# A change to a kernel

A Trainium2 kernel in raw Bass. Each change is traced through the code before it is run; then its result is given, and at the end why.

## The inputs

From the reference program:

~~~python
D_MODEL = 2048
BATCH = 1
SEQ = 256
DEPTH = 2
N_MIXERS = 2
N_ATTN_LAYERS = (DEPTH + 1) // 2
N_SSM_LAYERS = DEPTH // 2
N_HEADS = 16
HEAD_DIM = D_MODEL // N_HEADS
DILATED_GROUPS = ((128, 1), (512, 4), (2048, 16))
N_DGROUPS = len(DILATED_GROUPS)
ATTN_BLOCK = 128
QK_COLS = N_DGROUPS * N_HEADS * HEAD_DIM
V_COLS = N_HEADS * HEAD_DIM
ATTN_IN_COLS = 2 * QK_COLS + V_COLS
SSM_GROUP = 16
SSM_NGROUPS = D_MODEL // SSM_GROUP
SSM_STATE = 64
STEP_MIN = 0.001
STEP_MAX = 0.1
D_FF = 5632
CONV_W = 3
EPS = 1e-6
kernel_name = "hybrid_dilated_attn_s5_convffn_adaln"
~~~

The reference program's inputs, by name, type and shape:

~~~text
x: float32 [1, 256, 2048]
c: float32 [1, 2048]
ada_w: float32 [2, 2048, 12288]
ada_b: float32 [2, 12288]
norm1_g: float32 [2, 2048]
norm2_g: float32 [2, 2048]
attn_w_in: float32 [1, 2048, 14336]
attn_w_out: float32 [1, 2048, 2048]
ssm_w_in: float32 [1, 2048, 2048]
ssm_log_step: float32 [1, 128]
ssm_a_re: float32 [1, 128, 64]
ssm_a_im: float32 [1, 128, 64]
ssm_b_re: float32 [1, 128, 64, 16]
ssm_b_im: float32 [1, 128, 64, 16]
ssm_c_re: float32 [1, 128, 16, 64]
ssm_c_im: float32 [1, 128, 16, 64]
ssm_d: float32 [1, 2048]
ssm_w_gate: float32 [1, 2048, 2048]
ssm_w_out: float32 [1, 2048, 2048]
ffn_w_up: float32 [2, 2048, 11264]
ffn_conv_w: float32 [2, 3, 11264]
ffn_conv_b: float32 [2, 11264]
ffn_w_down: float32 [2, 5632, 2048]
final_norm_g: float32 [2048]
~~~

## The kernel

This version passes the check below. Parts that the changes do not touch are left out, as marked.

~~~python
import functools
import math
from contextlib import ExitStack
import numpy as np
import concourse.bass as bass
from concourse import mybir
F32 = mybir.dt.float32
F32R = mybir.dt.float32r
I32 = mybir.dt.int32
ALU = mybir.AluOpType
ACT = mybir.ActivationFunctionType
AX = mybir.AxisListType
P = 128
D = 2048
T = 256
KT = D // P
HEADS = 16
GROUPS = ((128, 1), (512, 4), (2048, 16))
NG = len(GROUPS)
# ... lines 20 to 22 left out
HALF = FB // 2
EPS = 1e-6
SG, SC, SP_ = 128, 16, 64
TILES = SG * SP_ // P
# ... lines 27 to 29 left out
LAG = 4
RAW = 8
S5_RAW = 4
MODW = 1024
FIRST_PARTS = (0, 2, 1, 3)
EARLY, EARLY_ALONE = 9, 10
MODB = MODW // P
# ... lines 37 to 39 left out
CHUNK = 4
NCH = T // CHUNK
# ... lines 42 to 60 left out
def plan():
# ... lines 62 to 65 left out
    def add(name, count, nblocks, parts, ring=RAW, ada=None, halves=False, sum_due=None, take_due=None):
        nonlocal base, blocks, last_ring
        pieces = [(b, *p) for b in range(nblocks) for p in parts]
        if halves:
            pieces = [(n * nblocks + b, k0, nk, True) for n, (k0, nk, _) in enumerate(parts) for b in range(nblocks)]
# ... lines 71 to 136 left out
def build(nc, a, out):
    st = plan()
    ctx = ExitStack()
    with ctx:
        def sb(name, shape, dt=F32):
            return ctx.enter_context(nc.sbuf_tensor(name, [P, *shape], dt))
        def bank(name, shape):
            return ctx.enter_context(nc.psum_tensor(name, [P, *shape], F32))
        def sem(name):
            return ctx.enter_context(nc.semaphore(name))
        with nc.sbuf_tensor("before", [P, 2 * HALF * T + 2 * KT * T], F32) as before:
            pass
        a_hl, h_hl = sb("a_hl", [HALF, 2, T], F32R), sb("h_hl", [KT, 2, T], F32R)
        a_hi, a_lo, h_hi, h_lo = a_hl[:, :, 0], a_hl[:, :, 1], h_hl[:, :, 0], h_hl[:, :, 1]
        w_hi, w_lo = sb("w_hi", [LAG, PIECE * P], F32R), sb("w_lo", [LAG, PIECE * P], F32R)
        x = sb("x", [KT, T])
        raw = sb("raw", [RAW, PIECE * P])
        ada = sb("ada", [ADA, MODW])
        acc = sb("acc", [MODW])
        work = sb("work", [6016])
        ident = sb("ident", [P])
        mean_w = sb("mean_w", [P])
        meansq, root, rstd, newton = (sb("meansq", [2])[:], sb("root", [2])[:], sb("rstd", [2])[:],
                                      sb("newton", [2])[:])
        primer = sb("primer", [1])
        square = sb("square", [T])
        sumsq = sb("sumsq", [T])
        last_square = sb("last_square", [T])
        mod = sb("mod", [2, 12 * MODB])
        mod_b = sb("mod_b", [2, 12 * MODB])
        gains = sb("gains", [5, KT])
        hscale = sb("hscale", [KT])
# ... lines 169 to 174 stand in the diff
        power = sb("power", [TILES, 3, 2])
        not_first, own = sb("not_first", [NCH]), sb("own", [8])
        zero = sb("zero", [1])
        def cut(region, offset, *shape):
            n = int(np.prod(shape))
            v = region[:, offset:offset + n]
            if len(shape) == 2:
                v = v.rearrange("p (a b) -> p a b", a=shape[0])
            if len(shape) == 3:
                v = v.rearrange("p (a b c) -> p a b c", a=shape[0], b=shape[1])
            if len(shape) == 5:
                v = v.rearrange("p (a b c d e) -> p a b c d e", a=shape[0], b=shape[1], c=shape[2], d=shape[3])
            if len(shape) == 4:
                v = v.rearrange("p (a b c d) -> p a b c d", a=shape[0], b=shape[1], c=shape[2])
            return v, offset + n
        raw_flat = raw[:, :, :].rearrange("p a b -> p (a b)")
        a_flat = before[:, 0:2 * HALF * T]
# ... lines 192 to 198 stand in the diff
        lam_t, o = cut(a_flat, o, 4, 2, SP_)
        t4a, o = cut(a_flat, o, TILES, 4)
        t4b, o = cut(a_flat, o, TILES, 4)
        prep, o = cut(a_flat, o, 14, TILES)
        acc_spare = raw[:, RAW - 1, :]
        t16a, _ = cut(raw_flat, (RAW - 1) * MODW, TILES, SC)
        t16b, _ = cut(raw_flat, (RAW - 2) * MODW, TILES, SC)
        early = [cut(h_flat, (KT + 4 * n) * T, MODW)[0] for n in range(4)]
        early += [cut(a_flat, 0, MODW)[0]] + [ada[:, n, :] for n in range(ADA)]
        partial = [cut(work, o, T)[0] for o in (3584, 3840, 4096, 4352, 4608, 4864, 3072, 5120, 5376, 2048, 2304, 2560,
                                                2816, 5632)]
        hf, o = cut(work, 0, 8, T)
        normed, _ = cut(work, 0, KT, T)
        qk, o = cut(work, 0, 2, 6, T)
        v_t, o = cut(work, o, T)
        v_sb, o = cut(work, o, 2, P)
        rel, o = cut(work, o, NG, T)
        s0, o = cut(work, o, NG, P)
        s1, o = cut(work, o, NG, T)
        p_t, o = cut(work, o, 3 * P)
        taps, o = cut(work, 2048, FB, 2, 3)
        tap_b, o = cut(work, o, FB, 2)
        conv, o = cut(work, 2400, 2, 2, T)
        whole, _ = cut(work, 5472, 2, T)
        silu, o = cut(work, o, 2, T)
        gated, o = cut(work, o, 2, T)
        ef_in, o = cut(work, 0, 2, 4, 8, 8)
# ... lines 226 to 233 left out
        bp_a, o = cut(work, 4448, 4, 2, SP_)
        bp_b, o = cut(work, o, 4, 2, SP_)
        bp_o, _ = cut(ada[:, :, :].rearrange("p a b -> p (a b)"), 3072, 2, 4, 2, SP_)
        ada_flat = ada[:, :, :].rearrange("p a b -> p (a b)")
        u, o = cut(ada_flat, 0, 4, CHUNK, NCH)
        bp, o = cut(ada_flat, o, 2, 4, 2, SP_)
        kd, o = cut(ada_flat, o, 2, CHUNK, 8, SC)
        bst, o = cut(ada_flat, o, 2, 4, 2, 2 * SC)
        magt, o = cut(ada_flat, o, 2, 4, NCH)
        raw_up = raw_flat[:, S5_RAW * PIECE * P:]
        tab, o = cut(raw_up, 0, 2, 4, 2, NCH)
        cp, o = cut(raw_up, o, 2, 4, 5, 2 * SC)
        xst, o = cut(raw_up, o, 2, 2, 4, NCH)
        u_rows, o = cut(raw_up, o, 2, 4, NCH)
        turn_a, o = cut(work, 0, 2, 4, NCH)
        turn_b, o = cut(work, o, 2, 4, NCH)
        zin, o = cut(work, o, 2, 4, NCH)
        z, o = cut(work, o, 2, 4, NCH)
        c_wide, o = cut(work, 2400, 2, 4, CHUNK * 2, 2 * SC)
        ypre, _ = cut(acc[:, :], 0, 2, T)
        geluo, _ = cut(acc[:, :], 512, 2, T)
        gfull, o = cut(work, 0, 2, T)
        sig, o = cut(work, o, 2, T)
        gmul, o = cut(work, o, 2, T)
        proj = [bank("proj0", [512]), bank("proj1", [512])]
        ps1 = bank("ps1", [1024])
        ps0 = bank("ps0", [512])
        pturn = bank("pturn", [512])
# ... lines 262 to 268 stand in the diff
        k_ps = [pmisc[:, 0:CHUNK * SC], pout[:, 0:CHUNK * SC]]
        y_ps = [ps0, pturn]
        lam_ps = pmisc[:, :].rearrange("p (h g s) -> p h g s", h=4, g=2)
        ef_d = nc.dram_tensor("ef_d", [KT, P, 256], F32, kind="Internal").ap()
        cw_d = nc.dram_tensor("cw_d", [KT, P, 4 * 2 * SC], F32, kind="Internal").ap()
        lam_d = nc.dram_tensor("lam_d", [2, KT, CHUNK * 512], F32, kind="Internal").ap()
        lamr_d = nc.dram_tensor("lamr_d", [KT, 2, SC, CHUNK * 512], F32, kind="Internal").ap()
        tab_d = nc.dram_tensor("tab_d", [KT, P, 512], F32, kind="Internal").ap()
        cp_d = nc.dram_tensor("cp_d", [KT, P, 640], F32, kind="Internal").ap()
        bp_d = nc.dram_tensor("bp_d", [KT, P, 512], F32, kind="Internal").ap()
        u_d = nc.dram_tensor("u_d", [KT, P * T], F32, kind="Internal").ap()
        consts_in, ones_ready = sem("consts_in"), sem("ones_ready")
        x_in, root_ready = sem("x_in"), sem("root_ready")
        raw_in = [sem(f"raw_in{s}") for s in range(RAW)]
        ada_in = [sem(f"ada_in{s}") for s in range(ADA)]
        hi_ready, lo_ready, piece_done, block_out = sem("hi_ready"), sem("lo_ready"), sem("piece_done"), sem("block_out")
        cs_ready = sem("cs_ready")
        ada_summed, ada_used = sem("ada_summed"), sem("ada_used")
        mod_summed, mod_ready = sem("mod_summed"), sem("mod_ready")
        prep_link, prep_done = sem("prep_link"), sem("prep_done")
        ef_out, cw_out = sem("ef_out"), sem("cw_out")
        lam_made, lam_turned, lam_copied, lam_out, lamr_out = (
            sem("lam_made"), sem("lam_turned"), sem("lam_copied"), sem("lam_out"), sem("lamr_out"))
        scale_made, c_in, prep_in, first_link = sem("scale_made"), sem("c_in"), sem("prep_in"), sem("first_link")
        early_in = [sem(f"early_in{s}") for s in range(EARLY)]
        first_in = [sem(f"first_in{s}") for s in range(ADA)]
        early_added, early_summed = sem("early_added"), sem("early_summed")
        first_sq, first_sum, coef_made = sem("first_sq"), sem("first_sum"), sem("coef_made")
# ... lines 297 to 364 left out
        def _(sp):
            sp.dma_start(cs[:], a["c"]).then_inc(c_in, 16)
            def early_piece(e):
                slot, _, behind = early_place(e)
# ... lines 369 to 372 left out
            def first_weights(j):
                s = st["qkv0"]
                sp.wait_ge(ada_summed, 21 + j)
                blk, k0, nk, _ = s.pieces[j]
                sp.dma_start(raw[:, j % s.ring, 0:nk * P], a["w_in"][blk // 7, blk % 7][:, k0 * P:(k0 + nk) * P]).then_inc(
                    raw_in[j % s.ring], 16)
            for n in range(2 * KT):
                place, landed_, _, behind = first_place(n)
                wait(sp, ada_summed, behind)
                sp.dma_start(place, a["ada_w"][0, n % KT, FIRST_PARTS[n // KT]]).then_inc(landed_, 16)
# ... lines 383 to 390 left out
            def weights(name, src, done=0):
                s = st[name]
                def load(i, j):
                    blk, k0, nk, _ = s.pieces[j]
# ... lines 395 to 419 left out
                d = a["w_down"][layer]
                for half, h in enumerate("ab"):
                    u0 = 22 * half
                    n = st[f"up{layer}{h}"]
                    pairs = n.blocks // 2
                    weights(f"up{layer}{h}", lambda i, b: w[u0 + pairs * i + b // 2, b % 2])
                    done = u0 + pairs * n.count
                    weights(f"up{layer}{h}_end", lambda i, b: w[done + b // 2, b % 2])
                    weights(f"down{layer}{h}", lambda i, b: d[half, i * st[f"down{layer}{h}"].blocks + b])
            weights("qkv0", lambda i, b: a["w_in"][b % 14 // 7, b % 7], done=2)
            weights("qkv1", lambda i, b: a["w_in"][2 + b // 7, b % 7])
            weights("qkv", lambda i, b: a["w_in"][2 * i + 4 + b // 7, b % 7])
            weights("attn_out", lambda i, b: a["w_out"][b])
            ffn(0)
            weights("ssm_in", lambda i, b: a["ssm_w_in"][b])
            weights("gate", lambda i, b: a["ssm_w_gate"][b])
            weights("ssm_out", lambda i, b: a["ssm_w_out"][b])
            ffn(1)
            for q in range(4):
                sp.wait_ge(out_ready, 4 * q + 4)
                sp.dma_start(out[:, 4 * q:4 * q + 4, :], normed[:, 4 * q:4 * q + 4, :]).then_inc(out_done, 16)
            sp.wait_ge(out_done, 64)
        @block.scalar
        def _(act):
            act.dma_start(prep[:, 0:3, :], a["ssm_p"]).then_inc(prep_in, 16)
            act.wait_ge(c_in, 16)
            act.wait_ge(ones_ready, 1)
# ... lines 447 to 453 stand in the diff
            for k in range(KT):
                nc.scalar.activation(squares[:, k, :], x[:, k, :], ACT.Square).then_inc(first_sq, 1)
            act.wait_ge(consts_in, 16 * 9)
            def high(s):
                def f(i, j):
                    _, _, nk, _ = s.pieces[j]
                    act.wait_ge(raw_in[j % s.ring], s.landed(i, j))
                    wait(act, piece_done, s.number(i, j) - LAG + 1)
                    nc.scalar.activation(w_hi[:, j % LAG, 0:nk * P], raw[:, j % s.ring, 0:nk * P],
                                         ACT.Copy).then_inc(hi_ready, 1)
                return f
            def split_first(name, over):
                for j in range(HI_FIRST):
                    high(st[name])(0, j)
                    for f in over.pop(j, ()):
                        f()
                for due in sorted(over):
                    for f in over[due]:
                        f()
            def take_root(number):
                nc.scalar.activation(primer[:], ones[:, 0:1], ACT.Sqrt)
                act.wait_ge(norm_link, 5 * number + 1)
                nc.scalar.activation(root, meansq, ACT.Sqrt).then_inc(root_ready, 1)
            def norm(number, layer, shift, k0=0, nk=KT, root_taken=False, following=None):
                if number and not root_taken:
                    take_root(number)
                for k in range(k0, k0 + nk):
                    if following and k == 11:
                        high(st[following])(0, HI_FIRST)
                    act.wait_ge(norm_full, KT * number + k + 1)
                    nc.scalar.activation(h_hi[:, k, :], hf[:, k % 8, :], ACT.Identity,
                                         bias=mod[:, layer, shift + k:shift + k + 1], scale=1.0).then_inc(norm_hi, 1)
            def block_ready(s, i, b):
# ... lines 487 to 503 left out
            def spread_lam(g):
                def f(i):
                    act.wait_ge(lam_out, 32)
                    act.dma_start(lamr_d[:, g], lam_d[g].unsqueeze(1).broadcast_to([KT, SC, CHUNK * 512])).then_inc(lamr_out, 16)
# ... lines 508 to 517 left out
            def evacuate(s, i0, hl, m):
                def f(i):
# ... lines 520 to 529 left out
                    if s.wide:
                        nc.scalar.activation(dst, proj[(7 * hl + m) % 2][:, T:2 * T], ACT.Copy).then_inc(q_tail, 1)
                        return
                    nc.scalar.activation(dst, proj[(7 * hl + m) % 2][:, 0:T], ACT.Copy).then_inc(block_out, 1)
                return f
            def hold(b):
                def f(i):
                    block_ready(st["qkv0"], i, b)
                    nc.scalar.activation(partial[b], proj[b % 2][:, 0:T], ACT.Copy).then_inc(block_out, 1)
# ... lines 539 to 652 left out
            def up(name, layer, carry):
# ... lines 654 to 656 left out
                def tail(pl, side):
                    def f(i):
# ... lines 659 to 661 left out
                        nc.scalar.activation(whole[:, side, :], proj[side][:, T:2 * T], ACT.Copy).then_inc(up_tail, 1)
                    return f
                def tap2(pl, side):
                    def f(i):
# ... lines 666 to 672 left out
                        nc.scalar.activation(conv[:, pl % 2, side, :], whole[:, side, :] if s.wide else proj[side][:, 0:T],
# ... lines 674 to 743 left out
            def take_u(n):
                def f(i):
                    block_ready(s5, i, n)
                    wait(act, ypre_done, n - 3)
                    nc.scalar.activation(u[:, n % 4], proj[n % 2][:, 0:T].rearrange("p (a j) -> p j a", j=CHUNK),
# ... lines 749 to 759 left out
            def widen_c(n):
                def f(i):
# ... lines 762 to 764 left out
                    for g in range(2):
                        rows = slice(g * SP_, (g + 1) * SP_)
                        ins = nc.scalar.activation(
                            c_wide[rows, n % 2, :, :, g * SC:(g + 1) * SC],
                            cp[rows, n % 2, :, 1:5, :].rearrange("p q k (r o) -> p q (k r) o", r=2), ACT.Copy)
                    ins.then_inc(cw_made, 1)
# ... lines 771 to 793 left out
            def gate(b):
                def f(i):
# ... lines 796 to 798 left out
                    nc.scalar.activation(sig[:, b % 2, :], proj[b % 2][:, 0:T], ACT.Sigmoid).then_inc(block_out, 1)
# ... lines 800 to 816 left out
        def _(dve):
            V = nc.vector
            links = [0]
            def link(ins):
                links[0] += 1
                ins.then_inc(prep_link, 1)
# ... lines 823 to 837 left out
            def add_piece(v, slot, k, done):
                c = cs[:, k:k + 1]
# ... lines 840 to 845 left out
            def early_add(e):
                k = e % KT
                v, c = (acc[:], acc_late)[e // KT], cs[:, k:k + 1]
                slot, use, _ = early_place(e)
# ... lines 850 to 856 left out
            def take_early(n):
                part = FIRST_PARTS[2 + n]
                cols = slice(part * MODB, (part + 1) * MODB)
# ... lines 860 to 864 left out
                V.tensor_scalar(meansq, mean_ps, EPS, None, ALU.add).then_inc(norm_link, 1)
                dve.wait_ge(root_ready, number + 1)
                V.reciprocal(rstd, root).then_inc(norm_link, 1)
                dve.wait_ge(norm_link, base + 2)
                V.tensor_tensor(newton, rstd, rstd, ALU.mult).then_inc(norm_link, 1)
                dve.wait_ge(norm_link, base + 3)
                V.scalar_tensor_tensor(out=newton, in0=newton, scalar=-0.5, in1=meansq, op0=ALU.mult,
                                       op1=ALU.mult).then_inc(norm_link, 1)
                dve.wait_ge(norm_link, base + 4)
                V.scalar_tensor_tensor(out=rstd, in0=newton, scalar=1.5, in1=rstd, op0=ALU.add,
                                       op1=ALU.mult).then_inc(norm_link, 1)
            def tiles(number, mod_layer, shift, k0, nk):
                dve.wait_ge(rstd_out, number + 1)
                def low_part(k):
                    dve.wait_ge(norm_hi, KT * number + k + 1)
                    V.scalar_tensor_tensor(out=h_lo[:, k, :], in0=hf[:, k % 8, :],
                                           scalar=mod[:, mod_layer, shift + k:shift + k + 1],
                                           in1=h_hi[:, k, :].bitcast(F32), op0=ALU.add, op1=ALU.subtract).then_inc(norm_lo, 1)
                for k in range(k0, k0 + nk):
                    if k >= 8:
                        dve.wait_ge(norm_lo, KT * number + k - 7)
                    V.scalar_tensor_tensor(out=hf[:, k % 8, :], in0=x[:, k, :], scalar=hscale[:, k:k + 1], in1=rstd_ps,
                                           op0=ALU.mult, op1=ALU.mult).then_inc(norm_full, 1)
                    if k >= k0 + 2:
                        low_part(k - 2)
                low_part(k0 + nk - 2)
                low_part(k0 + nk - 1)
            def take_first(q):
# ... lines 893 to 904 stand in the diff
                dve.wait_ge(mod_ready, 2 * half + 2)
                V.scalar_tensor_tensor(out=hscale[:, ks], in0=mod[:, 0, KT:2 * KT][:, ks], scalar=1.0,
                                       in1=gains[:, 0, ks], op0=ALU.add, op1=ALU.mult).then_inc(scale_made, 1)
                dve.wait_ge(scale_made, half + 1)
            def take_mod(layer, part, done):
                dve.wait_ge(mod_summed, done - 4)
                cols = bass.ds(part * MODB, MODB)
                V.tensor_tensor(mod[:, layer, cols], mod_ps, mod_b[:, layer, cols], ALU.add).then_inc(mod_ready, 1)
            def low(s):
                def f(i, j):
                    _, _, nk, _ = s.pieces[j]
                    dve.wait_ge(hi_ready, s.number(i, j) + 1)
                    V.tensor_tensor(w_lo[:, j % LAG, 0:nk * P], raw[:, j % s.ring, 0:nk * P],
                                    w_hi[:, j % LAG, 0:nk * P].bitcast(F32), ALU.subtract).then_inc(lo_ready, 1)
                    if s.ada:
                        part = ada_part_done(s.name) + i
                        for late_by, k in s.ada[2].get(j, ()):
                            p = part + late_by
                            if k == 0:
                                if s.name == "qkv1":
                                    dve.wait_ge(prep_done, 1)
                                else:
                                    wait(dve, mod_summed, 1 if s.name == "qkv" and isinstance(i, int) else p - 4)
                                if s.name == "gate":
                                    dve.wait_ge(g_lo, KT)
                            dve.wait_ge(ada_in[k % ADA], 16 * (5 + 4 * (p - 4) + k // ADA + 1))
                            add_piece(sums_of(s, late_by), k % ADA, k, KT * (p - 4) + k)
# ... lines 932 to 941 left out
            def take_parts(s, late):
                if s.own_part:
                    layer, part0, _ = s.ada
# ... lines 945 to 958 left out
            c2 = float(np.float32(np.floor((2 * math.pi - c1) * 2 ** 20) / 2 ** 20))
# ... lines 960 to 994 left out
            link(V.tensor_tensor(m1, mag[:], cos, ALU.mult))
            link(V.tensor_tensor(m2, mag[:], sin, ALU.mult))
            four = lambda v: v.rearrange("p (n q) -> p n q", q=4)
            step_of = lambda k: (power[:, :, k, 0], power[:, :, k, 1])
            link(V.tensor_copy(power[:, :, 0, 0], m1))
            link(V.tensor_copy(power[:, :, 0, 1], m2))
            for k in (1, 2):
                (ar, ai), (br, bi) = step_of(k - 1), step_of(k)
                link(V.tensor_tensor(m3, ai, ai, ALU.mult))
                link(V.tensor_tensor(br, ar, ar, ALU.mult))
                link(V.tensor_tensor(br, br, m3, ALU.subtract))
                link(V.scalar_tensor_tensor(out=bi, in0=ar, scalar=2.0, in1=ai, op0=ALU.mult, op1=ALU.mult))
            (br, bi) = step_of(1)
            link(V.memset(lam[:, :, 3, :, 0], 1.0))
            link(V.memset(lam[:, :, 3, :, 1], 0.0))
            for r, v in ((0, m1), (1, m2)):
                link(V.tensor_copy(lam[:, :, 2, :, r], four(v)))
            for r, v in ((0, br), (1, bi)):
                link(V.tensor_copy(lam[:, :, 1, :, r], four(v)))
            link(V.tensor_tensor(m3, m1, br, ALU.mult))
            link(V.tensor_tensor(m4, m2, bi, ALU.mult))
            link(V.tensor_tensor(lam[:, :, 0, :, 0], four(m3), four(m4), ALU.subtract))
            link(V.tensor_tensor(m3, m1, bi, ALU.mult))
            link(V.tensor_tensor(m4, m2, br, ALU.mult))
            V.tensor_tensor(lam[:, :, 0, :, 1], four(m3), four(m4), ALU.add).then_inc(lam_made, 1)
            for _ in range(2):
                link(V.tensor_tensor(mag[:], mag[:], mag[:], ALU.mult))
            dve.wait_ge(first_sq, KT)
            V.tensor_reduce(sumsq[:], squares.rearrange("p k t -> p t k"), AX.X, ALU.add).then_inc(first_sum, 1)
            dve.wait_ge(first_sum, 1)
            dve.wait_ge(consts_in, 16 * 9)
            V.tensor_copy(hscale[:], gains[:, 0, :]).then_inc(coef_made, 1)
            take_first(0)
            for e in range(6):
                early_add(e)
            inverse_root(0)
            low(st["qkv0"])(0, 0)
            low(st["qkv0"])(0, 1)
            take_first(1)
            first_scale(0)
            tiles(0, 0, 0, 0, 8)
            def early_adds(j):
                def f(i):
                    for e in early_at(j):
                        early_add(e)
                return f
            def second_half(i):
                take_early(0)
                take_early(1)
                first_scale(1)
                tiles(0, 0, 0, 8, 8)
            def norm(number, mod_layer, shift, after):
                wait(dve, mod_ready, after)
                if shift is None:
                    V.tensor_copy(hscale[:], gains[:, number, :]).then_inc(scale_made, 1)
                else:
                    V.scalar_tensor_tensor(out=hscale[:], in0=mod[:, mod_layer, shift + KT:shift + 2 * KT], scalar=1.0,
                                           in1=gains[:, number, :], op0=ALU.add, op1=ALU.mult).then_inc(scale_made, 1)
                inverse_root(number)
                dve.wait_ge(scale_made, number + 2)
                if shift is not None:
                    tiles(number, mod_layer, shift, 0, KT)
# ... lines 1057 to 1061 left out
            def join(b):
                def f(i):
# ... lines 1064 to 1068 left out
                    V.tensor_tensor(v_t if m == 6 else qk[:, hl, m, :], proj[b % 2][:, 0:T], partial[b], ALU.add
                                    ).then_inc(block_out, 1)
                return f
            def gather(s, i0, hl, m):
                def f(i):
# ... lines 1074 to 1076 left out
                    V.tensor_tensor(dst, proj[b % 2][:, 0:T], dst, ALU.add).then_inc(block_out, 1)
                return f
            def softmax(i0, hl):
                def f(i):
# ... lines 1081 to 1088 left out
                    V.scalar_tensor_tensor(out=s1, in0=rel, scalar=slope,
                                           in1=ps1[:, 0:NG * T].rearrange("p (g k) -> p g k", g=NG),
# ... lines 1091 to 1138 left out
            def table(n):
                def f(i):
# ... lines 1141 to 1144 left out
                    for k, t in ((0, tab_a), (1, tab_b)):
                        V.tensor_tensor(t, e[:, 2 + k].unsqueeze(3).broadcast_to([P, 8, 8, 8]),
                                        e[:, k].unsqueeze(2).broadcast_to([P, 8, 8, 8]), ALU.mult).then_inc(tab_link, 1)
# ... lines 1148 to 1152 left out
            def c_powers(n):
                def f(i):
                    done = 8 * n
                    dve.wait_ge(cp_in_s[n % 3], 16 * (n // 3 + 1))
                    for nk, to, k in ((1, 1, 0), (2, 2, 1), (1, 4, 2)):
                        m = nk * 2 * SC
                        c = cp_o[:, n % 3, :, 0:nk, :].rearrange("p q k m -> p q (k m)")
                        for t, r in ((cp_a, 0), (cp_b, 1)):
                            V.tensor_tensor(t[:, :, 0:m], c, power[:, 4 * n:4 * n + 4, k, r:r + 1].broadcast_to([P, 4, m]),
# ... lines 1162 to 1164 left out
                        for x in range(nk):
                            half = lambda t, r: t[:, :, (2 * x + r) * SC:(2 * x + r + 1) * SC]
                            V.tensor_tensor(cp_o[:, n % 3, :, to + x, 0:SC], half(cp_a, 0), half(cp_b, 1), ALU.add)
                            ins = V.tensor_tensor(cp_o[:, n % 3, :, to + x, SC:2 * SC], half(cp_a, 1), half(cp_b, 0),
                                                  ALU.subtract)
                        if to < 4:
                            ins.then_inc(cp_link, 1)
                            done += 1
                            dve.wait_ge(cp_link, done)
                    ins.then_inc(cp_made, 1)
                return f
            def b_powers(n):
                def f(i):
# ... lines 1178 to 1180 left out
                    for t, r in ((bp_a, 0), (bp_b, 1)):
                        V.tensor_tensor(t, b, v[:, :, r, :].unsqueeze(2).broadcast_to([P, 4, 2, SP_]),
# ... lines 1183 to 1188 left out
            def residual(name, layer, gate, carry=None, keep=False):
# ... lines 1190 to 1192 left out
                def add(b):
                    def f(i):
# ... lines 1195 to 1199 left out
                        if s.wide:
                            V.scalar_tensor_tensor(out=x[:, k, :], in0=proj[b % 2][:, T:2 * T], scalar=g, in1=x[:, k, :],
                                                   op0=ALU.mult, op1=ALU.add).then_inc(tail_added, 1)
                            dve.wait_ge(tail_added, tails_before(name) + k + 1)
                        V.scalar_tensor_tensor(out=x[:, k, :], in0=proj[b % 2][:, 0:T], scalar=g, in1=x[:, k, :],
# ... lines 1205 to 1222 left out
            def up(name, layer, carry):
# ... lines 1224 to 1227 left out
                def join_halves(pl, side):
                    def f(i):
                        pair = pair0 + i * (s.blocks // 2) + pl
                        dve.wait_ge(up_tail, 2 * (pair - first_wide_pair) + side + 1)
                        V.tensor_tensor(whole[:, side, :], proj[side][:, 0:T], whole[:, side, :], ALU.add
                                        ).then_inc(block_out, 1)
                    return f
                def taps10(pl, side):
                    def f(i):
# ... lines 1237 to 1242 left out
                        src, made = (whole[:, side], conv2) if s.wide else (proj[side], block_out)
# ... lines 1244 to 1283 left out
            over_ri = lambda v: v.unsqueeze(1).broadcast_to([P, 2, 4, NCH])
            def spread_k(n):
                def f(i):
                    dve.wait_ge(kb_done, n + 1)
                    wait(dve, y_done, n - 1)
                    V.tensor_tensor(kd[:, n % 2],
                                    k_ps[n % 2].rearrange("p (k o) -> p k o", k=CHUNK).unsqueeze(2).broadcast_to([P, CHUNK, 8, SC]),
                                    own[:].unsqueeze(1).unsqueeze(3).broadcast_to([P, CHUNK, 8, SC]),
# ... lines 1292 to 1322 left out
            def skip(n):
                def f(i):
                    dve.wait_ge(y_done, n + 1)
                    wait(dve, gelu_done, n - 1)
                    V.scalar_tensor_tensor(out=ypre[:, n % 2, :].rearrange("p (a j) -> p j a", j=CHUNK), in0=u[:, n % 4],
                                           scalar=dskip[:, n:n + 1],
# ... lines 1329 to 1356 left out
        def _(pool):
# ... lines 1358 to 1371 left out
            def link(ins):
                links[0] += 1
                ins.then_inc(ef_link, 1)
# ... lines 1375 to 1378 left out
            wide = lambda v, w: v.unsqueeze(2).broadcast_to([P, TILES, w])
# ... lines 1380 to 1412 left out
            nothing = zero[:].unsqueeze(2).broadcast_to([P, TILES, 8])
# ... lines 1414 to 1417 left out
            def mix(i0, hl):
                def f(i):
                    head = 2 * (i + i0) + hl
                    pool.wait_ge(rden_ready, head + 1)
                    for n, v in ((0, s0), (1, s1)):
# ... lines 1423 to 1426 left out
                        G.tensor_tensor(v[:, 0, :], v[:, 0, :], small[:, 6 + n:7 + n].broadcast_to([P, P + n * P]),
# ... lines 1428 to 1478 left out
            def magnitudes(n):
                def f(i):
                    wait(pool, scanned, 2 * (n - 1))
                    G.tensor_tensor(magt[:, n % 2], mag[:, 4 * n:4 * n + 4].unsqueeze(2).broadcast_to([P, 4, NCH]),
                                    not_first[:].unsqueeze(1).broadcast_to([P, 4, NCH]), ALU.mult).then_inc(mag_made, 1)
# ... lines 1484 to 1521 left out
        def _(pe):
            mm = nc.tensor.matmul
            def products(s, hi, lo, ready, cross=False):
                def piece(i, j, signals, cut_at=None, rest=False):
# ... lines 1526 to 1532 left out
                    o = proj[b % 2][:, 0:T]
                    both = proj[b % 2][:, :]
                    hl = a_hl if hi is a_hi else h_hl
                    for k in range(cut_at if rest else k0, cut_at if cut_at and not rest else k0 + nk):
                        if first:
                            ready(k + 1)
                        w = slice((k - k0) * P, (k - k0 + 1) * P)
                        end = last and k == k0 + nk - 1
                        if s.wide:
                            if end:
                                mm(o, w_lo[:, j % LAG, w], hi[:, k, :], start=False, stop=False)
                            ins = mm(both, w_hi[:, j % LAG, w], hl[:, k].rearrange("p c t -> p (c t)"), start=(k == 0),
                                     stop=end)
                            if not end:
                                ins = mm(o, w_lo[:, j % LAG, w], hi[:, k, :], start=False, stop=False)
                            continue
                        mm(o, w_hi[:, j % LAG, w], hi[:, k, :], start=(k == (k0 if held else 0)), stop=False)
                        mm(o, w_hi[:, j % LAG, w], lo[:, k, :], start=False, stop=False)
                        ins = mm(o, w_lo[:, j % LAG, w], hi[:, k, :], start=False, stop=end)
                    if signals:
                        ins.then_inc(piece_done, signals)
# ... lines 1554 to 1564 left out
            def sum_part(v, done, *sources):
# ... lines 1566 to 1568 left out
                for c in range(MODB):
                    ins = mm(mod_ps[:, c:c + 1], v[:, c * P:(c + 1) * P], ones[:, 0:1], start=True, stop=True)
                ins.then_inc(mod_summed, 1)
# ... lines 1572 to 1575 left out
                        if s.name in HEADS_BEFORE:
                            pe.wait_ge(v_ready, 2 * (i + HEADS_BEFORE[s.name]) + (2 if s.name == "qkv0" else 1))
                        sum_part(sums_of(s), before + i, (ada_used, KT * (before + i - 4) + KT))
                    late.setdefault(s.sum_due, []).append(f)
            def mean(number):
                if number:
                    pe.wait_ge(sumsq_made, (KT - 1) * number)
                    pe.wait_ge(last_squared, number)
                else:
                    pe.wait_ge(first_sum, 1)
                for b in range(2):
                    ins = mm(mean_ps[:, b:b + 1], sumsq[:, b * P:(b + 1) * P], mean_w[:, 0:1], start=True, stop=not number)
                    if number:
                        ins = mm(mean_ps[:, b:b + 1], last_square[:, b * P:(b + 1) * P], mean_w[:, 0:1], start=False,
                                 stop=True)
                ins.then_inc(mean_ready, 1)
            def spread_root(number):
                pe.wait_ge(norm_link, 5 * (number + 1))
                for b in range(2):
                    ins = mm(rstd_ps[:, b * P:(b + 1) * P], rstd[:, b:b + 1].broadcast_to([P, P]), ident[:],
                             start=True, stop=True)
                ins.then_inc(rstd_out, 1)
            def norm(number):
                mean(number)
                spread_root(number)
            def h_ready(number):
                return lambda k: pe.wait_ge(norm_lo, KT * number + k)
            pe.wait_ge(cs_ready, 1)
            for n in range(2 * KT):
                q, k = divmod(n, KT)
                if n == 18:
                    pe.wait_ge(consts_in, 16 * 9)
                    pe.wait_ge(lam_made, 1)
                    flat = lam.rearrange("p n j q r -> p (n j q r)")
                    for h in range(4):
                        ins = nc.tensor.transpose(pmisc[:, h * P:(h + 1) * P], flat[:, h * P:(h + 1) * P], ident[:])
                    ins.then_inc(lam_turned, 1)
                if n == 24:
# ... lines 1614 to 1622 stand in the diff
            pe.wait_ge(lam_copied, 1)
            pe.wait_ge(mod_ready, 2)
            def sum_early(n):
                def f(i):
                    v = (acc[:], acc_late)[n]
                    pe.wait_ge(early_added, KT * (n + 1))
                    for c in range(MODB):
                        ins = mm(early_ps[n][:, c:c + 1], v[:, c * P:(c + 1) * P], ones[:, 0:1], start=True, stop=True)
                    ins.then_inc(early_summed, 1)
                return f
            def scores(i0, hl):
                def f(i):
                    head = 2 * (i + i0) + hl
                    pe.wait_ge(block_out, 7 * head + 21)
                    wait(pe, s_biased, 2 * head)
                    for g in range(NG):
                        mm(ps0[:, g * P:(g + 1) * P], qk[:, hl, g, 0:P], qk[:, hl, NG + g, 0:P], start=True, stop=True)
                    for g in range(NG):
                        ins = mm(ps1[:, g * T:(g + 1) * T], qk[:, hl, g, P:T], qk[:, hl, NG + g, :], start=True, stop=True)
                    ins.then_inc(scores_done, 1)
                    wait(pe, v_ready, head)
                    pe.wait_ge(mod_ready, 4 + i + i0 + hl if i0 else 4)
                    for b in range(2):
                        ins = nc.tensor.transpose(pmisc[:, b * P:(b + 1) * P], v_t[:, b * P:(b + 1) * P], ident[:])
                    ins.then_inc(v_turned, 1)
                return f
            def turn(i0, hl):
                def f(i):
# ... lines 1651 to 1653 left out
                    for c, v in enumerate((s0[:, 0, :], s1[:, 0, 0:P], s1[:, 0, P:T])):
                        ins = nc.tensor.transpose(pturn[:, c * P:(c + 1) * P], v, ident[:])
                    ins.then_inc(p_turned, 1)
                return f
            def values(i0, hl):
                def f(i):
# ... lines 1660 to 1663 left out
                    mm(pout[:, 0:T], v_sb[:, 0, :], p_t[:, 0:T], start=True, stop=False)
                    mm(pout[:, P:T], v_sb[:, 1, :], p_t[:, T:T + P], start=False, stop=True).then_inc(pv_done, 1)
# ... lines 1666 to 1703 left out
            def chunk_sums(n):
                def f(i):
# ... lines 1706 to 1708 left out
                    for q in range(4):
                        for r in range(2):
                            for g in range(2):
                                rows = slice(g * SP_, (g + 1) * SP_)
                                ins = mm(e_ps[n % 2][rows, r, q, :], bp[rows, n % 2, q, r, :], u_rows[rows, n % 2, q, :],
                                         start=True, stop=True)
                    ins.then_inc(e_done, 1)
                return f
            def kernels_of(n):
                def f(i):
# ... lines 1719 to 1721 left out
                    for q in range(4):
                        for r in range(2):
                            ins = mm(k_ps[n % 2][32 * q:32 * q + 32].rearrange("p (k o) -> p k o", k=CHUNK),
                                     bst[:, n % 2, q, r, :], cp[:, n % 2, q, 0:CHUNK, r * SC:(r + 1) * SC],
                                     start=(r == 0), stop=(r == 1))
                    ins.then_inc(kb_done, 1)
                return f
            def outputs(n):
                def f(i):
# ... lines 1731 to 1736 left out
                    for k in range(CHUNK):
                        mm(y[:, k * NCH:T], kd[:, n % 2, k].rearrange("p g o -> p (g o)"),
                           u[:, n % 4, 0:CHUNK - k, :].rearrange("p j a -> p (j a)"), start=(k == 0), stop=False)
                    for j in range(CHUNK):
                        for r in range(2):
                            for q in range(4):
                                ins = mm(y[32 * q:32 * q + 32, j * NCH + 1:(j + 1) * NCH], c_wide[:, n % 2, q, 2 * j + r, :],
                                         xst[:, n % 2, r, q, 0:NCH - 1], start=False, stop=(j == CHUNK - 1 and r == 1))
                    ins.then_inc(y_done, 1)
# ... lines 1746 to 1757 left out
def kernel(**inputs):
    import concourse.bacc as _bacc
    from concourse.bass_utils import run_bass_kernel_spmd as _run
    v = {k: np.asarray(x) for k, x in inputs.items()}
    cols = lambda m: m.reshape(*m.shape[:-1], -1, P)
    blocks = lambda w: w.reshape(w.shape[0] // P, P, w.shape[1] // P, P).transpose(2, 1, 0, 3)
    flat = lambda w: np.ascontiguousarray(w).reshape(*w.shape[:-2], -1)
    L = v["ada_w"].shape[0]
    def states(m):
        m = m.reshape(KT, 4, 2, 2, SP_, SC)
        w = np.zeros((KT, 2, SP_, 4, 2, 2, SC), np.float32)
# ... lines 1769 to 1771 left out
    arrays = {
# ... lines 1773 to 1776 left out
        "gains": np.stack([v["norm1_g"][0], v["norm2_g"][0], v["norm1_g"][1], v["norm2_g"][1], v["final_norm_g"]])
        .reshape(5, KT, P).transpose(2, 0, 1),
        "w_in": flat(blocks(v["attn_w_in"][0]).reshape(7, HEADS, P, KT, P).transpose(1, 0, 2, 3, 4)),
        "w_out": flat(blocks(v["attn_w_out"][0])),
        "ssm_w_in": flat(blocks(v["ssm_w_in"][0])),
        "ssm_w_gate": flat(blocks(v["ssm_w_gate"][0])),
        "ssm_w_out": flat(blocks(v["ssm_w_out"][0])),
        "w_up": np.stack([flat(blocks(v["ffn_w_up"][l]).reshape(2, FB, P, KT, P).transpose(1, 0, 2, 3, 4))
                          for l in range(L)]),
        "w_down": np.stack([np.stack([flat(blocks(v["ffn_w_down"][l][h * HALF * P:(h + 1) * HALF * P]))
                                      for h in range(2)]) for l in range(L)]),
        "conv_w": v["ffn_conv_w"].reshape(L, 3, 2, FB, P).transpose(0, 4, 3, 2, 1),
        "conv_b": v["ffn_conv_b"].reshape(L, 2, FB, P).transpose(0, 3, 2, 1),
        "ssm_d": cols(v["ssm_d"])[0].T,
        "ssm_p": np.stack([m.reshape(TILES, P).T for m in (
            v["ssm_a_re"][0], v["ssm_a_im"][0], np.repeat(v["ssm_log_step"][0][:, None], SP_, 1))], 1),
        "ssm_b": np.repeat(np.stack([m.reshape(KT, 4, 2, SP_, SC).transpose(0, 2, 4, 1, 3)
                                     for m in (v["ssm_b_re"][0], v["ssm_b_im"][0])], 4), CHUNK, 2).reshape(KT, P, 512),
        "ssm_bs": states(np.stack([v["ssm_b_re"][0], v["ssm_b_im"][0]], 1)),
        "ssm_c": np.stack([m.reshape(TILES, 2, SC, SP_).transpose(1, 3, 0, 2).reshape(P, TILES, SC)
                           for m in (v["ssm_c_re"][0], v["ssm_c_im"][0])], 2),
    }
    t = np.arange(P)[:, None, None] + P
    dist = t - np.arange(T)[None, None, :]
    dil = np.array([d for _, d in GROUPS])[None, :, None]
    span = np.array([w // d for w, d in GROUPS])[None, :, None]
    seen = (dist >= 0) & (dist % dil == 0) & (dist <= span * dil)
    arrays["rel"] = np.where(seen, -dist, NEG).astype(np.float32)
    slope = 2.0 ** (-8.0 * np.arange(1, HEADS + 1) / HEADS) / SCALE
    arrays["slopes"] = np.tile(slope.astype(np.float32), (P, 1))
    p = np.arange(P)
# ... lines 1808 to 1813 stand in the diff
    for name, m in arrays.items():
        maps["in_" + name] = m = np.ascontiguousarray(m)
        aps[name] = nc.dram_tensor("in_" + name, m.shape, F32, kind="ExternalInput").ap()
    aps["ada_w"] = aps["ada_w"].rearrange("l (k p) (h n) -> l k h p n", p=P, n=MODW)
    out = nc.dram_tensor("out", _OUT, F32, kind="ExternalOutput").ap()
    build(nc, aps, out)
    r = _run(nc, [maps], core_ids=[0])
    return r.results[0]["out"].transpose(1, 0, 2).reshape(D, T).T[None]
~~~

## The check

Each version is built for the chip and then run in the instruction-level simulator with its race detector on. The run must end, and the outputs must be finite and agree with the reference within bounds. A version can fail by a data race, a semaphore race, a deadlock, NaN or inf, wrong values, a read of memory that it has not written, or a refusal by the build. The simulator fills memory that was never written with NaN and refuses most reads of bytes that still belong to an earlier tile.

## Change 1, to the kernel above

~~~diff
--- before.py
+++ after.py
@@ -169,6 +169,7 @@
         cs = sb("cs", [KT])
         slopes = sb("slopes", [HEADS])
         ones = sb("ones", [2])
+        lane = sb("lane", [32])
         small = sb("small", [8])
         dskip = sb("dskip", [KT])
         mag = sb("mag", [TILES])
@@ -192,7 +193,7 @@
         h_flat = before[:, 2 * HALF * T:2 * HALF * T + 2 * KT * T]
         ef, _ = cut(a_flat, 8 * T, 4, TILES, 2, 8)
         squares, _ = cut(a_flat, 8 * T, KT, T)
-        diag, _ = cut(a_flat, 4 * T, 8, P)
+        diag, _ = cut(a_flat, 4 * T, MODB, 32)
         acc_late, _ = cut(a_flat, 4 * T, MODW)
         c_raw, o = cut(a_flat, 24 * T, TILES, 2, SC)
         lam, o = cut(a_flat, o, KT, CHUNK, 4, 2)
@@ -262,7 +263,7 @@
         pmisc = bank("pmisc", [512])
         pout = bank("pout", [512])
         mod_ps = pmisc[:, 256:256 + MODB]
-        first_ps = [[proj[0][:, :], proj[1][:, :]], [ps1[:, 0:512], ps1[:, 512:1024]]]
+        first_ps = [v.rearrange("p (c f) -> p c f", c=MODB) for v in (proj[0][:, 0:MODB * 32], ps1[:, 0:MODB * 32])]
         early_ps = [pout[:, 8:8 + MODB], pout[:, 8 + MODB:8 + 2 * MODB]]
         mean_ps, rstd_ps = pout[:, 0:2], pout[:, T:2 * T]
         e_ps = [ps1[:, q * 512:(q + 1) * 512].rearrange("p (r q a) -> p r q a", r=2, q=4) for q in range(2)]
@@ -447,7 +448,7 @@
             nc.scalar.activation(cs[:], cs[:], ACT.Silu).then_inc(cs_ready, 1)
             for dst, src in ((ident, a["ident"]), (mean_w, a["mean_w"]), (mod_b, a["ada_b"]),
                              (gains, a["gains"]), (slopes, a["slopes"]), (own, a["own"]),
-                             (not_first, a["not_first"]), (dskip, a["ssm_d"])):
+                             (not_first, a["not_first"]), (dskip, a["ssm_d"]), (lane, a["lane"])):
                 act.dma_start(dst[:], src).then_inc(consts_in, 16)
             act.dma_start(c_raw, a["ssm_c"]).then_inc(consts_in, 16)
             act.wait_ge(x_in, 16)
@@ -893,12 +894,11 @@
                 part = FIRST_PARTS[q]
                 cols = slice(part * MODB, (part + 1) * MODB)
                 dve.wait_ge(ada_summed, KT * (q + 1))
-                for b in range(2):
-                    V.tensor_tensor(diag[:, 4 * b:4 * b + 4, :], first_ps[q][b].rearrange("p (a b) -> p a b", a=4),
-                                    ident[:].unsqueeze(1).broadcast_to([P, 4, P]), ALU.mult).then_inc(first_link, 1)
-                dve.wait_ge(first_link, 3 * q + 2)
+                V.tensor_tensor(diag, first_ps[q], lane[:].unsqueeze(1).broadcast_to([P, MODB, 32]), ALU.mult
+                                ).then_inc(first_link, 1)
+                dve.wait_ge(first_link, 2 * q + 1)
                 V.tensor_reduce(mod[:, 0, cols], diag, AX.X, ALU.add).then_inc(first_link, 1)
-                dve.wait_ge(first_link, 3 * q + 3)
+                dve.wait_ge(first_link, 2 * q + 2)
                 V.tensor_tensor(mod[:, 0, cols], mod[:, 0, cols], mod_b[:, 0, cols], ALU.add).then_inc(mod_ready, 1)
             def first_scale(half):
                 ks = slice(half * KT // 2, (half + 1) * KT // 2)
@@ -1614,9 +1614,11 @@
                     mean(0)
                 place, landed_, use, _ = first_place(n)
                 pe.wait_ge(landed_, 16 * use)
-                for b in range(2):
-                    ins = mm(first_ps[q][b], cs[:, k:k + 1].broadcast_to([P, P]),
-                             place[:, 512 * b:512 * b + 512], start=(k == 0), stop=(k == KT - 1))
+                columns = place.rearrange("p (c f) -> p c f", c=MODB)
+                for g in range(4):
+                    rows = slice(32 * g, 32 * g + 32)
+                    ins = mm(first_ps[q][rows], cs[:, k:k + 1].broadcast_to([P, 32]), columns[:, :, rows],
+                             start=(k == 0), stop=(k == KT - 1))
                 ins.then_inc(ada_summed, 1)
             spread_root(0)
             pe.wait_ge(ones_ready, 1)
@@ -1808,6 +1810,7 @@
     arrays["own"] = (p[:, None] // SC == np.arange(8)[None, :]).astype(np.float32)
     arrays["not_first"] = np.tile((np.arange(NCH) > 0).astype(np.float32), (P, 1))
     arrays["ident"] = np.eye(P, dtype=np.float32)
+    arrays["lane"] = (p[:, None] % 32 == np.arange(32)[None, :]).astype(np.float32)
     arrays["mean_w"] = np.full((P, P), 1.0 / D, np.float32)
     nc = _bacc.Bacc("TRN2", target_bir_lowering=False, num_devices=1, dynamic_dma_scratch_size=1024)
     aps, maps = {}, {}
~~~

### Trace

Step 1. The diff, in order.
- New SBUF buffer `lane`, [P, 32] F32, 128 bytes per partition.
- `diag` becomes [P, MODB, 32] at `a_flat` offset 4T, in place of [P, 8, P].
- `first_ps` becomes two [P, 8, 32] views, of `proj[0][:, 0:256]` and `ps1[:, 0:256]`. `proj[1]` and the second bank of `ps1` drop out.
- The ACT constants loop gains `(lane, a["lane"])`, one more DMA on `consts_in`.
- `take_first` does one masked multiply instead of two, with `first_link` targets 2q+1 and 2q+2.
- PE does four M=32 matmuls per `n` into quadrants 0 to 3, in place of two M=128 matmuls.
- The host adds `arrays["lane"]`.

Step 2. Space and `diag`. MODB = 1024 // 128 = 8, so `diag` spans 8·32 = 256 elements from a_flat[1024], where it used to span 1024. It stays inside its old footprint, which `acc_late` also covers. `lane` adds 128 bytes. The total cannot be formed, because the LAG buffers depend on PIECE, and `ada` on ADA, which are left out. The growth is small.

Step 3. Are the matmul operands legal and of matching shape? `place` is [P, 1024]. `columns = place.rearrange("p (c f) -> p c f", c=MODB)` is [P, 8, 128]. For g = 0, `columns[:, :, 0:32]` is [P, 8, 32], a moving operand of 256 columns. The stationary operand is `cs[:, k:k + 1].broadcast_to([P, 32])`, M = 32. The output `first_ps[q][0:32]` is [32, 8, 32], 1024 bytes in one bank. For g = 3 the output starts at partition 96. The Trainium skill's TensorE page places column tiles at output starts 0, 32, 64 and 96, so the starts are legal. Both inputs are fp32, as before.

Step 4. Can one quadrant's `start` clear another's sums? At n = 0 (k = 0), four matmuls each have start=True in the same bank. The Trainium skill's PSUM page says that the clear covers the bank times the quadrants written. With M = 32, g = 1 clears only partitions 32 to 63. At k = 7 all four accumulate, and at k = 15 they stop. All four share the full K = 128 row span, so they differ only in column tile, and that page allows different column tiles in one bank. The partial sums survive.

Step 5. Is the value right? PSUM at partition p = 32g + r, column (c, f), holds the sum over the contraction of cs times W[c·128 + 32g + f]. The mask `p % 32 == f` keeps f = r, giving W[c·128 + p]. For p = 70, c = 2: g = 2, r = 6, column 256 + 64 + 6 = 326 = 2·128 + 70. The reduce over the last axis gives [P, 8], the shape of `mod[:, 0, cols]`. The arithmetic is right.

Step 6. `first_link` counts. For q = 0, the multiply makes 1, the wait is for 1, the reduce makes 2 and the wait is for 2. For q = 1 the values are 3, 3, 4, 4. Printed lines elsewhere neither wait on nor increment it. The old 3q+2 and 3q+3 waits are gone together with the extra increment, so this chain balances.

Step 7. `ada_summed` counts and PSUM overlap. One increment per `n` still follows the last matmul, g = 3. The Trainium skill's TensorE page says that matmuls complete in program order, so this increment covers g = 0 to 2. DVE waits for 16·(q + 1): for q = 0 that is 16, and PE then moves to `ps1` for n = 16 onward while DVE reads `proj[0]`. The banks differ. Before `qkv0` uses `proj`, PE runs `pe.wait_ge(mod_ready, 2)`, which follows both masked reads.

Step 8. Who makes `lane` visible to DVE before `V.tensor_tensor(diag, first_ps[q], lane[:]...)`? The only printed DVE wait on the constants is `dve.wait_ge(consts_in, 16 * 9)`, just before `take_first(0)`. Counting the DMAs on `consts_in`: ident, mean_w, mod_b, gains, slopes, own, not_first, dskip is 8, lane makes 9, and `act.dma_start(c_raw, a["ssm_c"]).then_inc(consts_in, 16)` makes 10. The final value is now 160. Before the change it was 8 + 1 = 9 DMAs, 144, equal to the waited value.

Step 9. Were the waits raised? The diff touches none of them. `act.wait_ge(consts_in, 16 * 9)` after the squares, the DVE wait above, and PE's `pe.wait_ge(consts_in, 16 * 9)` at n = 18 all stay at 144. A value of 144 used to need every engine's increment from every DMA. Now 16 of the 160 may be missing, in any mixture.

Step 10. Does the queue order rescue the count, as "the first nine have landed"? All ten are issued from ACT. The Trainium skill's DMA page says that completion is not FIFO per issuing engine, and that a later DMA's early engine increments can fill the count for an earlier one. For example, some engines may already have delivered their increments for `c_raw` while others have yet to deliver theirs for `lane` or `ident`, and 144 is reached. The wait can therefore be met by different sets of increments.

Step 11. Do other waits order the missing DMA? `act.wait_ge(x_in, 16)` concerns `x`. `dve.wait_ge(first_sq, KT)` follows ACT's squares, which come before ACT's own constants wait, and ACT merely issued the DMAs. `ada_summed` concerns weights. PE's transposes read `ident` after the same 144. Nothing printed closes the gap. Even if same-queue completions were taken as ordered, `c_raw` would be the one left unguarded. Its reader is in left-out lines.

Step 12. Consequences on DVE: `V.tensor_copy(hscale[:], gains[:, 0, :])` and the `lane` multiply follow an ambiguous wait. The bytes read may be unlanded, so a data race on `gains`, `lane` or `ident` accompanies the semaphore fault. Values could even come out right in a given run, since the real landing times are probably early compared with 16 weight tiles.

Step 13. Weighing. The new PE tiling, the mask and the `first_link` renumbering hold. The fault is the tenth increment on `consts_in` against three waits left at 16 · 9. It is present on every schedule as an ambiguity of the wait, while the stale read behind it is only possible. The wait is met before the reads that depend on it, so a semaphore race is the likeliest first report, with a data race on a constant buffer as the second candidate.

Verdict before the run: it fails with a semaphore race (chance of passing: 4 in 100).

### Result

The version failed with a semaphore race.

~~~text
SemaphoreRace: Activation (I-2993) waits for semaphore $100 consts_in >= 144, which can be met by Activation (I-2965) (incremented it to 16), Activation (I-2966) (incremented it to 32), Activation (I-2967) (incremented it to 48), Activation (I-2968) (incremented it to 64), Activation (I-2969) (incremented it to 80), Activation (I-2970) (incremented it to 96), Activation (I-2971) (incremented it to 112), Activation (I-2972) (incremented it to 128), Activation (I-2973) (incremented it to 144) and also by Activation (I-2966) (incremented it to 32), Activation (I-2967) (incremented it to 48), Activation (I-2968) (incremented it to 64), Activation (I-2969) (incremented it to 80), Activation (I-2970) (incremented it to 96), Activation (I-2971) (incremented it to 112), Activation (I-2972) (incremented it to 128), Activation (I-2973) (incremented it to 144), Activation (I-2974) (incremented it t
~~~

## Trying a fix

Steps 8 to 10 found this fault. The message's Activation I-2993 waits for consts_in >= 144; increments I-2965 to I-2973 can meet it, and so can a set without I-2965 that takes in the tenth, I-2974, where the text is cut. The DMA of `lane` has to stay outside the first nine.

~~~diff
--- before.py
+++ after.py
@@ -449,5 +449,5 @@
             for dst, src in ((ident, a["ident"]), (mean_w, a["mean_w"]), (mod_b, a["ada_b"]),
                              (gains, a["gains"]), (slopes, a["slopes"]), (own, a["own"]),
-                             (not_first, a["not_first"]), (dskip, a["ssm_d"]), (lane, a["lane"])):
+                             (not_first, a["not_first"]), (dskip, a["ssm_d"])):
                 act.dma_start(dst[:], src).then_inc(consts_in, 16)
             act.dma_start(c_raw, a["ssm_c"]).then_inc(consts_in, 16)
@@ -456,4 +456,5 @@
                 nc.scalar.activation(squares[:, k, :], x[:, k, :], ACT.Square).then_inc(first_sq, 1)
             act.wait_ge(consts_in, 16 * 9)
+            act.dma_start(lane[:], a["lane"]).then_inc(consts_in, 16)
             def high(s):
                 def f(i, j):
@@ -1025,4 +1026,5 @@
             dve.wait_ge(consts_in, 16 * 9)
             V.tensor_copy(hscale[:], gains[:, 0, :]).then_inc(coef_made, 1)
+            dve.wait_ge(consts_in, 16 * 10)
             take_first(0)
             for e in range(6):
~~~

Nine DMAs again supply 144. ACT issues the tenth only after its own wait for 144, so that increment is ordered after all nine and disturbs no wait for 144, including any in left-out lines. DVE waits for 160 before `take_first(0)`, which covers `lane`. No wait of ACT before the new DMA needs that result, so no cycle appears. The remaining risk is a hidden fault in the four-quadrant matmuls or a left-out reader of `first_ps`. Chance of passing: 85 in 100.

The patched version passed the check.

The run confirms that the count was the only fault the check meets; it was not run on a chip. The patch cures it. It gives up the overlap of the `lane` DMA with the other constants: ACT issues it after its wait for 144. "The DMA of `lane` has to stay outside the first nine" is too strong: waits that ask for all ten would also close the count. No other printed place needs mending.

## Why change 1 failed

The deciding rule stands in the Trainium skill's DMA page: completion is not FIFO per issuing engine, and a later DMA's engine increments can fill the count for an earlier one. Before the change the exact total protected these waits, since `16 * 9` was all that `consts_in` could reach. A chip could therefore read stale `lane`, `gains` or `ident`. That is not run.

The trace in hindsight. Steps 8 to 10 hold and decided it. Step 12 lists `ident` among the consequences on DVE, but the change removed the printed DVE read of `ident`; its printed readers are on PE. Step 11 rested on left-out lines for the reader of `c_raw`. The data race that step 12 names as a consequence goes with the repair: in the patched version 144 again takes all of the first nine DMAs, and DVE waits for 160 before it reads `lane`. That pass also bears out, in the simulator, the closures of steps 3 to 7 on quadrant matmuls, mask and `first_link` counts; a chip run of them is not shown.

To carry over. When a change adds a DMA to a group that shares one semaphore, recount the group's increments and compare the total with every wait on that semaphore, on every engine; a wait below the total no longer says which DMAs have landed, unless the extra increments are ordered after that wait or after the increments that it counts.
